# A change to a kernel

A Trainium2 kernel in Tile. Each change is traced through the code before it is run; then its result is given, and at the end why.

## The inputs

From the reference program:

~~~python
D_MODEL = 1024
BATCH = 1
SEQ = 512
DEPTH = 2
DEC_BATCH = 8
DEC_SEQ = 8
PAST_LEN = 256
PAGE_SIZE = 128
BRANCH_WIDTH = D_MODEL // 2
N_BRANCH = 3
S5_WIDTH = BRANCH_WIDTH
S5_GROUP = 16
S5_GROUPS = S5_WIDTH // S5_GROUP
S5_STATE = 64
FOX_HEAD_DIM = 64
FOX_HEADS = BRANCH_WIDTH // FOX_HEAD_DIM
FOX_WIDTH = FOX_HEADS * FOX_HEAD_DIM
Q_BLOCK = 128
SSD_WIDTH = BRANCH_WIDTH
SSD_HEAD_DIM = 64
SSD_HEADS = SSD_WIDTH // SSD_HEAD_DIM
SSD_GROUPS = 2
SSD_STATE = 128
SSD_CONV = 4
SSD_CHUNK = 128
SSD_CONV_DIM = SSD_WIDTH + 2 * SSD_GROUPS * SSD_STATE
D_IN = N_BRANCH * D_MODEL + S5_WIDTH + 3 * FOX_WIDTH + FOX_HEADS + SSD_WIDTH + SSD_CONV_DIM + SSD_HEADS
D_FF = ((8 * D_MODEL // 3 + 127) // 128) * 128
N_EXPERTS = 8
TOP_K = 2
D_FF_EXPERT = D_MODEL
N_DENSE = (DEPTH + 1) // 2
N_MOE = DEPTH // 2
ALPHA = (2 * DEPTH) ** 0.25
BETA = (8 * DEPTH) ** -0.25
LN_EPS = 1e-5
RMS_EPS = 1e-5
kernel_name = 'hybrid_s5_fox_ssd_decoder_step'
~~~

The reference program's inputs, by name, type and shape:

~~~text
x_prompt: float32 [1, 512, 1024]
x_sample: float32 [8, 8, 1024]
cache_k: float32 [2, 20, 128, 8, 64]
cache_v: float32 [2, 20, 128, 8, 64]
cache_logf: float32 [2, 20, 128, 8]
page_table: int32 [8, 2]
state_s5_re: float32 [2, 8, 32, 64]
state_s5_im: float32 [2, 8, 32, 64]
state_conv: float32 [2, 8, 3, 1024]
state_ssd: float32 [2, 8, 8, 64, 128]
w_in: float32 [2, 1024, 6672]
b_gate: float32 [2, 3, 1024]
b_fgate: float32 [2, 8]
s5_lam_re: float32 [2, 32, 64]
s5_lam_im: float32 [2, 32, 64]
s5_log_dt: float32 [2, 32]
s5_b_re: float32 [2, 32, 64, 16]
s5_b_im: float32 [2, 32, 64, 16]
s5_c_re: float32 [2, 32, 16, 64]
s5_c_im: float32 [2, 32, 16, 64]
s5_d: float32 [2, 512]
s5_w_glu: float32 [2, 512, 512]
s5_b_glu: float32 [2, 512]
ssd_conv_w: float32 [2, 4, 1024]
ssd_conv_b: float32 [2, 1024]
ssd_dt_bias: float32 [2, 8]
ssd_a_log: float32 [2, 8]
ssd_d: float32 [2, 8]
ssd_norm_w: float32 [2, 512]
w_branch_s5: float32 [2, 512, 1024]
w_branch_fox: float32 [2, 512, 1024]
w_branch_ssd: float32 [2, 512, 1024]
w_o: float32 [2, 1024, 1024]
ln1_g: float32 [2, 1024]
ln1_b: float32 [2, 1024]
ln2_g: float32 [2, 1024]
ln2_b: float32 [2, 1024]
ffn_w_gate: float32 [1, 1024, 2816]
ffn_w_up: float32 [1, 1024, 2816]
ffn_w_down: float32 [1, 2816, 1024]
moe_w_router: float32 [1, 1024, 8]
moe_b_router: float32 [1, 8]
moe_w_gate: float32 [1, 8, 1024, 1024]
moe_w_up: float32 [1, 8, 1024, 1024]
moe_w_down: float32 [1, 8, 1024, 1024]
~~~

## The kernel

This version passes the check below. Parts that the changes do not touch are left out, as marked.

~~~python
import math
from contextlib import ExitStack
import concourse.bass as bass
import concourse.tile as tile
from concourse import mybir
from concourse._compat import with_exitstack
F32 = mybir.dt.float32
F32R = mybir.dt.float32r
I32 = mybir.dt.int32
U32 = mybir.dt.uint32
AF = mybir.ActivationFunctionType
OP = mybir.AluOpType
AX = mybir.AxisListType
ET = mybir.EngineType
PSUM = bass.MemoryType.PSUM
DRAM = bass.MemoryType.DRAM
P = 128
D = 1024
NP_ = 512
NB, NS = 8, 8
T = NP_ + NB * NS
HF = T // 2
# ... lines 23 to 28 left out
NE, FE = 8, 1024
CAP = 192
FLAG, SLAG = 2, 1
@with_exitstack
def decoder_step(ctx, tc, A, O):
    nc = tc.nc
    act, dve, pool, pe, sp = nc.scalar, nc.vector, nc.gpsimd, nc.tensor, nc.sync
    consts = ctx.enter_context(tc.tile_pool(name="consts", bufs=1))
    wk = ctx.enter_context(tc.tile_pool(name="wk", bufs=2))
    ps = ctx.enter_context(tc.tile_pool(name="ps", bufs=1, space=PSUM))
    dr = ctx.enter_context(tc.tile_pool(name="dr", bufs=1, space=DRAM))
    xx = ctx.enter_context(ExitStack())
    xp_ = xx.enter_context(tc.tile_pool(name="xx", bufs=1))
    wp = xx.enter_context(tc.tile_pool(name="wp", bufs=2))
    ctx.enter_context(tc.manual_schedule(engines={ET.SP}))
    cur = {}
    def U(tag, shape, dt=F32, name="u"):
        return cur["pool"].tile(shape, dt, name=name, tag=tag, bufs=cur["bufs"][tag])
# ... lines 47 to 50 left out
    def phase(name, **bufs):
        st_ = ExitStack()
        cur["pool"] = st_.enter_context(tc.tile_pool(name=name, bufs=1, reuse_waits="tile"))
        cur["bufs"] = bufs
        return st_
    def W5(name="w"):
        return U("W", [P, 512], F32, name)
    def V5(name="v"):
        return wk.tile([P, 512], F32, name=name, tag="v5", bufs=4)
    def MM(n=HF, name="mm"):
        return ps.tile([P, 512], F32, name=name, tag="mm", bufs=2)
    def PX(name="px"):
        return ps.tile([P, 512], F32, name=name, tag="px", bufs=2)
    def PA(name="pa"):
        return ps.tile([P, 512], F32, name=name, tag="pa", bufs=1)
    def PF(name="pf"):
        return ps.tile([P, 512], F32, name=name, tag="pf", bufs=2)
    def P5(name="p5"):
        return ps.tile([P, 512], F32, name=name, tag="p5", bufs=1)
    def cp(out, in_):
        return act.activation(out, in_, AF.Copy)
    def mul(e, out, a, b):
        e.tensor_tensor(out, a, b, op=OP.mult)
    def add(e, out, a, b):
        e.tensor_tensor(out, a, b, op=OP.add)
    def sub(e, out, a, b):
        e.tensor_tensor(out, a, b, op=OP.subtract)
    def stt(out, a, s, b, op0, op1):
        dve.scalar_tensor_tensor(out, a, s, b, op0=op0, op1=op1)
    def split(hi, lo, src, scale=1.0):
# ... lines 81 to 87 left out
    def bc(ap, axis, n):
        u = ap.unsqueeze(axis)
        shp = list(u.shape)
        shp[axis] = n
        return u.to_broadcast(shp)
    def dexp(out, x, n):
        ki_ = wk.tile([P, 80], I32, name="eki", bufs=1)
        f = wk.tile([P, 3, 80], F32, name="ef", bufs=1)
# ... lines 96 to 107 left out
    pool.iota(jp, pattern=[[1, P]], base=0, channel_multiplier=-1)
# ... lines 109 to 115 left out
    ones = br[:, 0:P]
# ... lines 117 to 120 left out
    pool.iota(pidx, pattern=[[0, 1]], base=0, channel_multiplier=1)
# ... lines 122 to 126 left out
    pool.iota(lb, pattern=[[1, 8], [0, 8]], base=0, channel_multiplier=0)
# ... lines 128 to 140 left out
    pool.iota(e8, pattern=[[1, 8]], base=0, channel_multiplier=0)
# ... lines 142 to 144 left out
    tokid = consts.tile([P, 5], I32, name="tokid")
    pool.iota(tokid, pattern=[[P, 5]], base=0, channel_multiplier=1)
    dve.tensor_scalar(blkc, e8[:64], pb[:64], None, op0=OP.is_equal)
    qv = wk.tile([P, 512], I32, name="qv", tag="v5", bufs=4)[:64, 0:64]
    pool.iota(qv, pattern=[[8, 8], [1, 8]], base=0, channel_multiplier=-1)
# ... lines 150 to 154 left out
    eps = consts.tile([P, 2], F32, name="eps")
# ... lines 156 to 162 left out
    sp.dma_start(out=pgt, in_=pt_flat.unsqueeze(0).to_broadcast([P, 16]))
# ... lines 164 to 167 left out
        dve.tensor_tensor(t, t, pidx.to_broadcast([P, 16]), op=OP.add)
# ... lines 169 to 171 left out
    def tr(out, in_, n):
        pe.transpose(out, in_, ident[:n, :n])
    def load_x():
        xs = A["x_sample"].rearrange("b t d -> (b t) d")
        for i in range(5):
            n = P if i < 4 else 64
            src = A["x_prompt"][0, i * P:(i + 1) * P, :] if i < 4 else xs
            xt = U("A", [P, D], name="xt")
            sp.dma_start(out=xt[:n], in_=src)
            for k0 in (0, 4):
                pt = PX("xp")
                pv = pt.rearrange("p (k t) -> p k t", k=4)
# ... lines 184 to 187 left out
    WB = dict(pool=wp, wr=3, wh=4, wl=4)
    def wt_(shape, dt, tag):
        return WB["pool"].tile(shape, dt, name=tag, tag=tag, bufs=WB[tag])
    def wload(src, c0, ncol, kt):
        raw = wt_([P, 8, P], F32, "wr")
        sp.dma_start(out=raw[:, :kt, :ncol], in_=src[:, c0:c0 + ncol].rearrange("(k p) c -> p k c", p=P))
        return raw
    def wsplit(raw, ncol, kt):
        w = []
        for a in range(0, kt, 4):
            n = min(4, kt - a)
            hi = wt_([P, 4, P], F32R, "wh")
            lo = wt_([P, 4, P], F32R, "wl")
# ... lines 201 to 211 left out
    HS = (slice(0, HF), slice(HF, T))
    def colblocks(src, c0, ncol, kt, x, evac, by_half=False):
        for hs in (((0,), (1,)) if by_half else ((0, 1),)):
# ... lines 215 to 220 left out
    X = (xh, xl)
# ... lines 222 to 242 left out
    def s5_prep(l):
        e = dve
        lam = V5("lam")[:16, 0:256].rearrange("p (i n) -> p i n", i=2)
        for i, nm in enumerate(("s5_lam_re", "s5_lam_im")):
# ... lines 247 to 254 left out
        sp.dma_start(out=dl, in_=A["s5_d"][l].rearrange("(g c) -> g c", c=16))
        pt = P5()
# ... lines 257 to 266 left out
        lr, li, dt, th, mag, kf, r, rc, wv, sn, cs, ar, ai, nr, den, qr, qi, t1 = [sm[:, i] for i in range(18)]
# ... lines 268 to 285 left out
        for src, off, dst in ((r, 0.0, sn), (r, math.pi / 2, cs)):
# ... lines 287 to 322 left out
        for i, nm in enumerate(("s5_b_re", "s5_b_im")):
# ... lines 324 to 327 left out
        for i, nm in enumerate(("s5_c_re", "s5_c_im")):
# ... lines 329 to 331 left out
        pt = P5()
# ... lines 333 to 336 left out
        for i in range(2):
            t_ = V5("bbd").rearrange("p (g a c) -> p g a c", g=16, a=2)
# ... lines 339 to 342 left out
        for q in range(4):
# ... lines 344 to 347 left out
            t_ = t256[:, 0:4]
# ... lines 349 to 378 left out
            for a in range(2):
                g0 = a * 16 + q * 4
# ... lines 381 to 388 left out
    def s5_scan_and_out(l, us):
# ... lines 390 to 394 left out
        V = [UA([P, 16, 73], name=f"V{i}") for i in range(2)]
# ... lines 396 to 399 left out
        for i, nm in enumerate(("state_s5_re", "state_s5_im")):
# ... lines 401 to 409 left out
        for q in range(4):
            bm = UA([P, 4, 2, P], name="bmu")
            act.dma_start(out=bm, in_=BD[l][:, q * 4:q * 4 + 4])
            for i in range(2):
                pt = P5()
                pv = pt[:, :288].rearrange("p (g k) -> p g k", g=4)
# ... lines 416 to 449 left out
        for b in range(1, 8):
            C = [bc(V[i][:, :, 8 + b * 8], 2, 7) for i in range(2)]
# ... lines 452 to 485 left out
        for q in range(4):
# ... lines 487 to 489 left out
            for a in range(2):
# ... lines 491 to 493 left out
                pv = pt[:, :288].rearrange("p (g k) -> p g k", g=4)
# ... lines 495 to 537 left out
    class V2:
        def __init__(self, ts):
            self.ts = ts
# ... lines 541 to 546 left out
    prm = [consts.tile([P, 104], F32, name=f"prm{l}") for l in range(2)]
    tokp = [consts.tile([P, 32], F32, name=f"tokp{l}") for l in range(2)]
    R_BG, R_L1G, R_L1B, R_L2G, R_L2B, R_CW, R_CB, R_GLU, R_NW = 0, 24, 32, 40, 48, 56, 88, 96, 100
    def load_params(l):
        rows = V5("prow")[:104, 0:P]
        for nm, r0, n in (("b_gate", R_BG, 24), ("ln1_g", R_L1G, 8), ("ln1_b", R_L1B, 8), ("ln2_g", R_L2G, 8),
                          ("ln2_b", R_L2B, 8), ("ssd_conv_w", R_CW, 32), ("ssd_conv_b", R_CB, 8),
                          ("s5_b_glu", R_GLU, 4), ("ssd_norm_w", R_NW, 4)):
# ... lines 555 to 558 left out
        pt = PX()
# ... lines 560 to 565 left out
        for i, nm in enumerate(("b_fgate", "ssd_dt_bias", "ssd_a_log", "ssd_d")):
# ... lines 567 to 570 left out
    def mixer(l):
        w_in = A["w_in"][l]
        raw = wload_fd(w_in)
# ... lines 574 to 576 left out
        mm3(o, w, 8, X, HS, m=16)
        for h in range(2):
            cp(fd[:, HS[h]], o[h])
        pt = PX()
        pv = pt[:, :80].rearrange("p (i c) -> p i c", c=16)
# ... lines 582 to 613 left out
        pt = PX()
        for j0 in (0, 4):
# ... lines 616 to 629 left out
        colblocks(w_in, C_U, 512, 8, X, ev_u, by_half=(l == 1))
# ... lines 631 to 638 left out
    def dense(src, c0, kt, x, hs=(0, 1)):
# ... lines 640 to 643 left out
    def kqv(l, w_in):
# ... lines 645 to 653 left out
        for j in range(4):
            cs = slice(j * P, (j + 1) * P)
# ... lines 656 to 675 left out
    def fox(l):
# ... lines 677 to 682 left out
        pt = PF()
# ... lines 684 to 687 left out
        pt = PF()
# ... lines 689 to 694 left out
        def front(hp, h, i):
# ... lines 696 to 703 left out
            hs = slice((h % 2) * 64, (h % 2) * 64 + 64)
# ... lines 705 to 708 left out
            s_ = W5("s")
# ... lines 710 to 717 left out
        def back(hp, h, i, s_):
# ... lines 719 to 721 left out
            hs = slice((h % 2) * 64, (h % 2) * 64 + 64)
# ... lines 723 to 747 left out
    def fox_sample(l):
# ... lines 749 to 754 left out
        off = lambda i: bass.IndirectOffsetOnAxis(ap=pgi[l][:, i:i + 1], axis=0)
# ... lines 756 to 763 left out
        def front(bp):
# ... lines 765 to 770 left out
            for k in range(4):
                for h2 in range(2):
                    hs = slice(h2 * 64, h2 * 64 + 64)
# ... lines 774 to 778 left out
            sc = ptS[:, :320]
            for e in range(2):
                b = 2 * bp + e
                kpg = []
                for g in range(2):
                    t_ = SW("kpg")
# ... lines 785 to 787 left out
                for i in range(2):
# ... lines 789 to 793 left out
                    t_ = SW("kk")
# ... lines 795 to 797 left out
                for k in range(4):
                    pe.matmul(se[:, 0:256], lhsT=qb[:, k * P + e * 64:k * P + e * 64 + 64],
                              rhs=kk[k // 2][:, (k % 2) * 256:(k % 2) * 256 + 256], start=(k == 0), stop=False,
                              skip_group_check=True)
                pe.matmul(se[:, 0:128], lhsT=lx[:, 2 * e], rhs=strict, start=False, stop=False, skip_group_check=True)
                pe.matmul(se[:, 0:256], lhsT=lx[:, 2 * e + 1], rhs=br[:, 128:384], start=False, stop=False,
                          skip_group_check=True)
# ... lines 805 to 817 left out
            s_ = SW("ss")
# ... lines 819 to 822 left out
        def back(bp, r_):
            s_, vpg = r_
# ... lines 825 to 841 left out
            for h2 in range(2):
                hs = slice(h2 * 64, h2 * 64 + 64)
# ... lines 844 to 846 left out
    def conv(l, w_in):
        pr = prm[l]
# ... lines 849 to 851 left out
        def ev_x(j, h, o):
            if h == 0:
                xpt[j] = wk.tile([P, 603], F32, name="xp", tag="xp", bufs=4)
# ... lines 855 to 866 left out
            t_ = wk.tile([P, T], F32, name="cvt", tag="xp", bufs=4)
# ... lines 868 to 878 left out
        for j0 in (0, 4):
# ... lines 880 to 882 left out
            t_ = SW("cvo")
            cp(t_[:27], pt[:27])
            pool.dma_start(out=O[7][l, 0, :, j0 * P:j0 * P + 512], in_=t_[0:3])
            pool.dma_start(out=O[14][l].rearrange("b j c -> (b j) c")[:, j0 * P:j0 * P + 512], in_=t_[3:27])
    def ssd(l):
        lf = S["lf"]
        adt = wk.tile([P, 5, 8], F32, name="adt", bufs=1)
        mul(dve, adt, lf[:, :, 1, :], bc(tokp[l][:, 16:24], 1, 5))
        pt = PX()
        for i, m in enumerate((tri, strict, ones)):
# ... lines 893 to 895 left out
        pt = PX()
        for i, m in enumerate((tri_b, strict_b)):
# ... lines 898 to 900 left out
        hsrc = A["state_ssd"][l].rearrange("b (a h) p n -> a (h p) b n", h=2)
        h0s = [U("T", [P, 2, 8, P], name="h0s") for g in range(2)]
# ... lines 903 to 908 left out
        for i in range(5):
            n = P if i < 4 else 64
            ts = slice(i * P, i * P + n)
# ... lines 912 to 918 left out
            pt = PX()
            for j in range(4):
                tr(pt[:n, j * P:(j + 1) * P], XC(j), P)
            xd, xdd, bt, yt = SW("xd"), SW("xdd"), SW("bt"), SW("yt")
            mul(dve, v8(xd[:n]), v8(pt[:n]), bc(dt[:n, i], 2, 64))
            mul(dve, v8(yt[:n]), v8(pt[:n]), bc(tokp[l][:n, 24:32], 2, 64))
            mul(pool, v8(xdd[:n]), v8(xd[:n]), bc(es[:n], 2, 64))
            pt = PX()
            for g in range(2):
                tr(pt[:n, g * P:(g + 1) * P], XC(4 + g), P)
# ... lines 929 to 932 left out
            mul(dve, gm, pt[:n, 256:512].rearrange("p (g l) -> p g l", g=2)[:, :, :n], bc(mtri[:n, :n], 1, 2))
            yd = P5("yd")
            for g in range(2):
                ma = SW("ma")
                mav = ma[:n].rearrange("p (h s) -> p h s", h=4)[:, :, :n]
                mul(pool, mav, bc(mstr[:n, :n], 1, 4), bc(adt[:n, i, g * 4:g * 4 + 4], 2, n))
                pd = PX()
# ... lines 940 to 945 left out
                mul(dve, mtv, mtv, bc(gm[:, g], 1, 4))
# ... lines 947 to 950 left out
            if i:
# ... lines 952 to 959 left out
                mul(dve, v8(dx[:n]), v8(yo[:n]), bc(ea[:n], 2, 64))
                add(dve, yt[:n], yt[:n], dx[:n])
            pt = PX()
            ptv = pt.rearrange("p (j t) -> p j t", j=4)
            for j in range(4):
                tr(ptv[:, j, :n], yt[:n, j * P:(j + 1) * P], n)
# ... lines 966 to 968 left out
            if i < 4:
                pt = PX()
# ... lines 971 to 976 left out
                else:
                    mul(dve, v8(sn), v8(st), bc(ex[:, 2, i], 2, 64))
                    add(dve, sn, sn, pt)
                st = sn
            if i == 3:
                pt = PX()
                for j in range(4):
                    tr(pt[:, j * P:(j + 1) * P], st[:, j * P:(j + 1) * P], P)
                t_ = SW("sto")
                cp(t_, pt)
                pool.dma_start(out=O[8][l, 0].rearrange("(a h) p n -> (h p) a n", h=2),
# ... lines 988 to 994 stand in the diff
            t_ = wk.tile([P, HF], F32, name="zt_", tag="h288", bufs=4)
            act.activation(t_, o, AF.Tanh, scale=0.5)
            stt(t_, t_, 1.0, o, OP.add, OP.mult)
            y_ = y2[j // 2][:, j % 2, HS[h]]
            mul(dve, y_, y_, t_)
        colblocks(w_in, C_Z, 512, 8, X, ev_z)
        yh = [U("C", [P, 2, T], F32R, name=f"ysh{i}") for i in range(2)]
# ... lines 1002 to 1011 stand in the diff
            for j in range(4):
                y_ = y2[j // 2][:, j % 2, HS[h]]
                mul(dve, y_, y_, rs)
                nw = pr[:, R_NW + j:R_NW + j + 1]
                act.activation(yh[j // 2][:, j % 2, HS[h]], y_, AF.Copy, scale=nw)
                stt(yl[j // 2][:, j % 2, HS[h]], y_, nw, yh[j // 2][:, j % 2, HS[h]].bitcast(F32), OP.mult, OP.subtract)
        return YV(yh, yl)
    def ssd_sample(l, adt, XC, xdd, bt, yo, h0s):
        adx = SW("adx")
        pool.tensor_copy(adx[:64].rearrange("p (h d) -> p h d", h=8), bc(adt[:64, 4, :], 2, 64))
        pt = PX()
# ... lines 1023 to 1027 left out
        for g in range(2):
# ... lines 1029 to 1031 left out
            pool.tensor_copy(bass.AP(tensor=cm.tensor, offset=cm.offset, ap=[cm.ap[0], [72, 8], [1, 8]]),
                             XC(6 + g).rearrange("p (b t) -> p b t", b=8))
            bmks = []
            for bh in range(2):
                bmk = SW("bmk")
                mul(pool, bmk[:64].rearrange("p (b n) -> p b n", b=4), bc(bt[:64, g * P:(g + 1) * P], 1, 4),
                    bc(blkc[:, bh * 4:bh * 4 + 4], 2, P))
                bmks.append(bmk)
            for q in range(2):
                hp = 2 * g + q
                t_ = h0s[g][:, q]
                for b4 in range(2):
                    pt = PX()
                    for e in range(4):
                        tr(pt[:, e * P:(e + 1) * P], t_[:, 4 * b4 + e, :], P)
# ... lines 1047 to 1052 left out
                for bh in range(2):
                    pt = PX()
                    pe.matmul(pt, lhsT=xdd[:64, hp * P:(hp + 1) * P], rhs=bmks[bh][:64], start=True, stop=True)
                    hv = t_[:, bh * 4:bh * 4 + 4, :]
                    mul(dve, hv, hv, bc(eto[:, hp, bh * 4:bh * 4 + 4], 2, P))
                    add(dve, hv, hv, pt.rearrange("p (b n) -> p b n", b=4))
                act.dma_start(out=hdst[hp], in_=t_)
    def wload_fd(w_in):
        raw = wt_([P, 8, P], F32, "wr")
        for i, c in enumerate((C_FG, C_DT)):
            sp.dma_start(out=raw[:, :, i * 8:(i + 1) * 8], in_=w_in[:, c:c + 8].rearrange("(k p) c -> p k c", p=P))
        return raw
    def gated(l, br_, j, yv):
        w_in = A["w_in"][l]
        wb = A[("w_branch_s5", "w_branch_fox", "w_branch_ssd")[br_]][l]
        o = dense(w_in, br_ * 1024 + j * P, 8, X)
        t = []
        for h in range(2):
            t.append(wk.tile([P, HF], F32, name="gt", tag="h288", bufs=4))
            c0 = R_BG + br_ * 8 + j
            act.activation(t[h], o[h], AF.Tanh, scale=0.5, bias=prm[l][:, c0:c0 + 1])
        o = dense(wb, j * P, 4, yv)
        for h in range(2):
            stt(t[h], t[h], 1.0, o[h], OP.add, OP.mult)
        return t
    def merge5(l, yv):
        for j in range(8):
            t = gated(l, 0, j, yv)
            for h in range(2):
                act.dma_start(out=MD[l][j, :, HS[h]], in_=t[h])
    def merge(l, yf, ys, mhl):
        for j in range(8):
            m5 = wk.tile([P, T], F32, name="m5", tag="xp", bufs=4)
            pool.dma_start(out=m5, in_=MD[l][j])
            for br_, y in ((1, yf), (2, ys)):
                t = gated(l, br_, j, y)
                for h in range(2):
                    add(dve, m5[:, HS[h]], m5[:, HS[h]], t[h])
            for h in range(2):
                split(mhl[0][:, j, HS[h]], mhl[1][:, j, HS[h]], m5[:, HS[h]])
    def load_yf(l):
        yh, yl = [[U("C", [P, 2, T], F32R, name=f"yf{q}{i}") for i in range(2)] for q in "hl"]
        for j in range(4):
            t = wk.tile([P, T], F32, name="yft", tag="xp", bufs=4)
            pool.dma_start(out=t, in_=FD[l][j])
            split(yh[j // 2][:, j % 2], yl[j // 2][:, j % 2], t)
        return YV(yh, yl)
    def hilo(y):
        yh = [UA([P, 2, T], F32R, name=f"yh{i}") for i in range(2)]
        yl = [UA([P, 2, T], F32R, name=f"yl{i}") for i in range(2)]
        for i in range(2):
            for k in range(2):
                split(yh[i][:, k], yl[i][:, k], y[i][:, k])
        return YV(yh, yl)
    def xsum(h, j):
# ... lines 1108 to 1145 stand in the diff
        hq = {}
        def front(f, hs):
            wg = wsplit(wload(wg_, f * P, P, 8), P, 8)
            og = [MM()[:, :HF] for h in hs]
            mm3(og, wg, 8, X, [HS[h] for h in hs])
            wu = wsplit(wload(wu_, f * P, P, 8), P, 8)
            ou = [PF()[:, :HF] for h in hs]
            mm3(ou, wu, 8, X, [HS[h] for h in hs])
            if f not in hq:
                hq[f] = U("H", [P, 2, T], F32R, name="hq")
            for h, g_, u_ in zip(hs, og, ou):
                sg = wk.tile([P, HF], F32, name="sg", tag="h288", bufs=4)
                act.activation(sg, g_, AF.Silu)
                mul(dve, sg, sg, u_)
                split(hq[f][:, 0, HS[h]], hq[f][:, 1, HS[h]], sg)
        class HV:
            def __init__(self, p_, f0):
                self.p, self.f0 = p_, f0
            def __getitem__(self, key):
                p_, k, s_ = key
                return hq[self.f0 + k][p_, self.p, s_]
        r = None
        for c, (f0, f1) in enumerate(((0, 8), (8, 15), (15, NF))):
            lead = 3 if c == 0 else 0
            for h in range(2 if lead else 0):
                for f in range(lead):
                    front(f, (h,))
            for f in range(f0 + lead, f1):
                front(f, (0, 1))
            if r is None:
# ... lines 1176 to 1181 stand in the diff
                        b = min(a + 8, f1)
                        w = wsplit(wload(wd_[a * P:b * P], j * P, P, b - a), P, b - a)
                        mm3(o, w, b - a, (HV(0, a), HV(1, a)), [HS[h] for h in hs], st=(a == f0), sp_=(b == f1))
                    for h, o_ in zip(hs, o):
                        r_ = r[j // 2][:, j % 2, HS[h]]
                        if c == 0:
# ... lines 1188 to 1203 stand in the diff
        s5_prep(0)
# ... lines 1205 to 1241 stand in the diff
        ix = sc[:, 80:120].bitcast(U32).rearrange("p (a b) -> p a b", a=5)
        for i in range(5):
            dve.max(mx[:, i], L[:, i])
            dve.max_index(ix[:, i], mx[:, i], L[:, i])
        ef = sc[:, 120:130].rearrange("p (a b) -> p a b", a=2)
        dve.tensor_copy(ef, ix[:, :, 0:2].rearrange("p i c -> p c i"))
        oh = sc[:, 130:210].rearrange("p (a b c) -> p a b c", a=2, b=5)
        for c in range(2):
            dve.tensor_tensor(oh[:, c], bc(e8f, 1, 5), bc(ef[:, c], 2, 8), op=OP.is_equal)
            dve.memset(oh[64:, c, 4], 0.0)
        cnt = sc[:, 210:250].rearrange("p (a b) -> p a b", a=5)
        add(dve, cnt, oh[:, 0], oh[:, 1])
        ls = sc[:, 250:298].rearrange("p (a b) -> p a b", a=6)
        dve.memset(ls[:, 0], 0.0)
        for i in range(5):
            add(dve, ls[:, i + 1], ls[:, i], cnt[:, i])
        pt = PX()
        pe.matmul(pt[:, :40], lhsT=bef, rhs=cnt, start=True, stop=False)
        pe.matmul(pt[:, :40], lhsT=ones, rhs=ls[:, 0:5], start=False, stop=True)
        pe.matmul(pt[:, 64:72], lhsT=ones, rhs=ls[:, 5], start=True, stop=True)
        tmp = sc[:, 298:378].rearrange("p (a b c) -> p a b c", a=2, b=5)
        rp = sc[:, 378:388].rearrange("p (a b) -> p a b", a=2)
# ... lines 1264 to 1285 stand in the diff
        dexp(de, de, 5)
# ... lines 1287 to 1321 stand in the diff
            for q in range(2):
                tr(pv[:, q, 0:P], g0[:, (k + q) * P:(k + q + 1) * P], P)
                tr(pv[:, q, P:CAP], g1[:64, (k + q) * P:(k + q + 1) * P], 64)
            split(xe[:, k:k + 2, 0], xe[:, k:k + 2, 1], pv)
        def mm2(o, w, x):
            for k in range(8):
                h_, l_ = w[k // 4]
                xf = x[:, k].rearrange("p a t -> p (a t)")
                if k < 7:
                    pe.matmul(o, lhsT=h_[:, k % 4, :], rhs=xf, start=(k == 0), stop=False)
                pe.matmul(o[:, 0:CAP], lhsT=l_[:, k % 4, :], rhs=x[:, k, 0], start=False, stop=False,
                          skip_group_check=True)
            pe.matmul(o, lhsT=h_[:, 3, :], rhs=xf, start=False, stop=True)
        def both(o, name):
            t = wk.tile([P, CAP], F32, name=name, tag="h288", bufs=4)
            cp(t, o[:, CAP:2 * CAP])
            add(dve, t, t, o[:, 0:CAP])
            return t
        he = U("HE", [P, 8, 2, CAP], F32R, name="he")
        for f in range(8):
            wg = wsplit(wload(wg_, f * P, P, 8), P, 8)
            og = MM()[:, :2 * CAP]
            mm2(og, wg, xe)
            wu = wsplit(wload(wu_, f * P, P, 8), P, 8)
            ou = PF()[:, :2 * CAP]
            mm2(ou, wu, xe)
            g_ = both(og, "eg")
            act.activation(g_, g_, AF.Silu)
# ... lines 1350 to 1356 stand in the diff
            mm2(o, w, he)
            y_ = both(o, "ey")
            pt = PX()
            tr(pt[:, 0:P], y_[:, 0:P], P)
# ... lines 1361 to 1404 stand in the diff
            ag = wk.tile([P, 4], F32, name="ag")
# ... lines 1406 to 1428 stand in the diff
        's5_b_im', 's5_c_re', 's5_c_im', 's5_d', 's5_w_glu', 's5_b_glu', 'ssd_conv_w', 'ssd_conv_b', 'ssd_dt_bias',
        'ssd_a_log', 'ssd_d', 'ssd_norm_w', 'w_branch_s5', 'w_branch_fox', 'w_branch_ssd', 'w_o', 'ln1_g', 'ln1_b',
        'ln2_g', 'ln2_b', 'ffn_w_gate', 'ffn_w_up', 'ffn_w_down', 'moe_w_router', 'moe_b_router', 'moe_w_gate',
        'moe_w_up', 'moe_w_down']
_OUTS = [(1, 512, 1024), (8, 8, 1024), (2, 1, 512, 8, 64), (2, 1, 512, 8, 64), (2, 1, 512, 8), (2, 1, 32, 64),
         (2, 1, 32, 64), (2, 1, 3, 1024), (2, 1, 8, 64, 128), (2, 8, 8, 8, 64), (2, 8, 8, 8, 64), (2, 8, 8, 8),
         (2, 8, 32, 64), (2, 8, 32, 64), (2, 8, 3, 1024), (2, 8, 8, 64, 128)]
def kernel(**inputs):
    import numpy as _np
    import concourse.bacc as _bacc
# ... lines 1439 to 1447 left out
    outs = [nc.dram_tensor(f"out_{i}_dram", s, F32, kind="ExternalOutput").ap() for i, s in enumerate(_OUTS)]
# ... lines 1449 to 1452 left out
~~~

## The check

Each version is built for the chip and then run in the instruction-level simulator with its race detector on. The run must end, and the outputs must be finite and agree with the reference within bounds. A version can fail by a data race, a semaphore race, a deadlock, NaN or inf, wrong values, a read of memory that it has not written, or a refusal by the build. The simulator fills memory that was never written with NaN and refuses most reads of bytes that still belong to an earlier tile. Tile gives a tile its slot at its first write; tiles of one tag take their slots in the order in which the code first writes them, while other ready work may be reordered; a deadlock over slots is found when the kernel is built. The race detector takes semaphore waits and drains, with what follows from them, as order. Queue order serves between TensorE's matmuls and transposes, except in the row-tile case below; on another engine it does not order a compute instruction's write after an earlier compute instruction's read, whatever the distance. It also counts as data races, when nothing orders them, two engines on one PSUM bank and 32-partition quadrant, reads included; two matmuls from different row tiles of one tiling mode into one bank and quadrant; and two Pool instructions in which different Q7 cores both read or both write the same 16 partitions, the cores being counted from each operand's start partition. A wait on an engine's compute instruction covers its earlier compute instructions. Most reads of SBUF or PSUM bytes last written under another tensor's name are refused, padding included.

## Change 1, to the kernel above

~~~diff
--- before.py
+++ after.py
@@ -988,7 +988,7 @@
                                in_=t_.rearrange("p (a n) -> p a n", a=4))
     def gate_z(l, w_in):
         pr = prm[l]
-        y2 = [U("Y", [P, 2, T], name=f"y2{i}") for i in range(2)]
+        y2 = [U("M", [P, 2, T], name=f"y2{i}") for i in range(2)]
         for j in range(4):
             pool.dma_start(out=y2[j // 2][:, j % 2], in_=YS[l][j])
         def ev_z(j, h, o):
@@ -1002,10 +1002,15 @@
         yl = [U("C", [P, 2, T], F32R, name=f"ysl{i}") for i in range(2)]
         for h in range(2):
             pt = PX()
+            s2 = U("L", [P, HF], F32, name="lns2")
             for j in range(4):
                 sq = wk.tile([P, HF], F32, name="sq", tag="h288", bufs=4)
                 act.activation(sq, y2[j // 2][:, j % 2, HS[h]], AF.Square)
-                pe.matmul(pt[:, :HF], lhsT=ones, rhs=sq, start=(j == 0), stop=(j == 3))
+                if j == 0:
+                    pool.tensor_copy(s2, sq)
+                else:
+                    add(pool, s2, s2, sq)
+            pe.matmul(pt[:, :HF], lhsT=ones, rhs=s2, start=True, stop=True)
             rs = wk.tile([P, HF], F32, name="rs", tag="h288", bufs=4)
             act.activation(rs, pt[:, :HF], AF.Sqrt, scale=0.25 / 512, bias=eps[:, 0:1])
             dve.reciprocal(rs, rs)
@@ -1108,38 +1113,77 @@
         t = wk.tile([P, HF], F32, name="xsum", tag="h288", bufs=4)
         add(pool, t, xh[:, j, HS[h]].bitcast(F32), xl[:, j, HS[h]].bitcast(F32))
         return t
-    def norm(r, h, pr, g0, b0, ecol, out):
-        R = lambda j: r[j // 2][:, j % 2, HS[h]]
-        pm = PX()
-        for j in range(8):
-            pe.matmul(pm[:, :HF], lhsT=ones, rhs=R(j), start=(j == 0), stop=(j == 7))
-        pv = PX()
-        for j in range(8):
-            stt(R(j), pm[:, :HF], -1.0 / 1024, R(j), OP.mult, OP.add)
-            sq = wk.tile([P, HF], F32, name="sq", tag="h288", bufs=4)
-            act.activation(sq, R(j), AF.Square)
-            pe.matmul(pv[:, :HF], lhsT=ones, rhs=sq, start=(j == 0), stop=(j == 7))
-        rs = wk.tile([P, HF], F32, name="rs", tag="h288", bufs=4)
-        act.activation(rs, pv[:, :HF], AF.Sqrt, scale=1.0 / 1024, bias=eps[:, ecol:ecol + 1])
-        dve.reciprocal(rs, rs)
-        for j in range(8):
-            mul(dve, R(j), R(j), rs)
-            act.activation(R(j), R(j), AF.Identity, scale=pr[:, g0 + j:g0 + j + 1], bias=pr[:, b0 + j:b0 + j + 1])
-            out(j, h, R(j))
+    def psum_(e, tiles, t):
+        e.tensor_tensor(t, tiles[0], tiles[1], op=OP.add)
+        for x in tiles[2:]:
+            e.tensor_tensor(t, t, x, op=OP.add)
+    class Norm:
+        def __init__(self, r, h):
+            self.R = lambda j: r[j // 2][:, j % 2, HS[h]]
+            self.h, self.j = h, 0
+            if h:
+                self.pm = PX()
+            else:
+                self.s = U("L", [P, HF], F32, name="lns")
+        def ready(self, j):
+            R = self.R
+            if self.h:
+                lo, self.j = self.j, (max(j - 1, 0) if j < 7 else 8)
+                for k in range(lo, self.j):
+                    pe.matmul(self.pm[:, :HF], lhsT=ones, rhs=R(k), start=(k == 0), stop=(k == 7))
+            elif j == 1:
+                add(pool, self.s, R(0), R(1))
+            elif j > 1:
+                add(pool, self.s, self.s, R(j))
+        def finish(self, pr, g0, b0, ecol, out):
+            R, h = self.R, self.h
+            if h:
+                pm = self.pm
+            else:
+                pm = PX()
+                pe.matmul(pm[:, :HF], lhsT=ones, rhs=self.s, start=True, stop=True)
+                s2 = U("L", [P, HF], F32, name="lns2")
+            pv = PX()
+            for j in range(8):
+                stt(R(j), pm[:, :HF], -1.0 / 1024, R(j), OP.mult, OP.add)
+                sq = wk.tile([P, HF], F32, name="sq", tag="h288", bufs=4)
+                act.activation(sq, R(j), AF.Square)
+                if h:
+                    pe.matmul(pv[:, :HF], lhsT=ones, rhs=sq, start=(j == 0), stop=(j == 7))
+                elif j == 0:
+                    pool.tensor_copy(s2, sq)
+                else:
+                    add(pool, s2, s2, sq)
+            if not h:
+                pe.matmul(pv[:, :HF], lhsT=ones, rhs=s2, start=True, stop=True)
+            rs = wk.tile([P, HF], F32, name="rs", tag="h288", bufs=4)
+            act.activation(rs, pv[:, :HF], AF.Sqrt, scale=1.0 / 1024, bias=eps[:, ecol:ecol + 1])
+            dve.reciprocal(rs, rs)
+            for j in range(8):
+                mul(dve, R(j), R(j), rs)
+                g_, b_ = pr[:, g0 + j:g0 + j + 1], pr[:, b0 + j:b0 + j + 1]
+                if h and j % 2:
+                    dve.tensor_scalar(R(j), R(j), g_, b_, op0=OP.mult, op1=OP.add)
+                else:
+                    act.activation(R(j), R(j), AF.Identity, scale=g_, bias=b_)
+                out(j, h, R(j))
     def to_x(j, h, v):
         split(xh[:, j, HS[h]], xl[:, j, HS[h]], v)
-    def mixer_out(l, mhl, out):
+    def mixer_out(l, mhl, out, done):
         r = [U("C", [P, 2, T], name=f"r{i}") for i in range(4)]
         def ev(j, h, o):
             stt(r[j // 2][:, j % 2, HS[h]], xsum(h, j), 2 * ALPHA, o, OP.mult, OP.add)
         for h in range(2):
+            nrm = Norm(r, h)
             for j in range(8):
                 w = wsplit(wload(A["w_o"][l], j * P, P, 8), P, 8)
                 o = MM()[:, :HF]
                 mm3([o], w, 8, mhl, [HS[h]])
                 ev(j, h, o)
-            norm(r, h, prm[l], R_L1G, R_L1B, 1, out)
-        return r
+                nrm.ready(j)
+            nrm.finish(prm[l], R_L1G, R_L1B, 1, out)
+            if done:
+                done(r, h)
     def ffn():
         wg_, wu_, wd_ = A["ffn_w_gate"][0], A["ffn_w_up"][0], A["ffn_w_down"][0]
         NF = DFF // P
@@ -1176,6 +1220,7 @@
                 r = [U("R", [P, 2, T], name=f"rf{i}") for i in range(4)]
             last = f1 == NF
             for hs in (((0,), (1,)) if last else ((0, 1),)):
+                nrm = Norm(r, hs[0]) if last else None
                 for j in range(8):
                     o = [MM()[:, :HF] for h in hs]
                     for a in range(f0, f1, 8):
@@ -1188,16 +1233,18 @@
                             stt(r_, xsum(h, j), ALPHA, o_, OP.mult, OP.add)
                         else:
                             add(dve, r_, r_, o_)
+                    if last:
+                        nrm.ready(j)
                 if last:
-                    norm(r, hs[0], prm[0], R_L2G, R_L2B, 0, to_x)
+                    nrm.finish(prm[0], R_L2G, R_L2B, 0, to_x)
     MA = dict(A=7, K=4, S=12, T=2, W=8)
-    MB = dict(C=8, Y=2, M=8, W=3)
-    def mixer_end(l, out):
+    MB = dict(C=8, M=8, W=2, L=2, RW=1)
+    def mixer_end(l, out, done=None):
         yf = load_yf(l)
         ys = gate_z(l, A["w_in"][l])
         mhl = [V2([U("M", [P, 2, T], F32R, name=f"m{q}{i}") for i in range(4)]) for q in "hl"]
         merge(l, yf, ys, mhl)
-        return mixer_out(l, mhl, out)
+        mixer_out(l, mhl, out, done)
     load_params(0)
     with phase("mix0", **MA):
         load_x()
@@ -1205,37 +1252,62 @@
         mixer(0)
     with phase("mix0b", **MB):
         mixer_end(0, to_x)
-    with phase("ffn", A=5, H=10, R=4):
+    with phase("ffn", A=5, H=10, R=4, L=2):
         load_params(1)
         s5_prep(1)
         ffn()
     X1D = dr.tile([T, D], F32, name="X1D")
-    YB = dr.tile([NE * CAP, D], F32, name="YB")
+    X1C = dr.tile([T, D], F32, name="X1C")
+    YB = dr.tile([(NE - 1) * CAP, D], F32, name="YB")
+    YL = dr.tile([CAP, D], F32, name="YL")
     YO = dr.tile([NE * 2 * CAP, D], F32, name="YO")
     TL = dr.tile([NE * T, 1], I32, name="TL")
     M = {}
     def route_init():
-        z = wk.tile([P, 512], I32, name="tlz", tag="v5", bufs=4)[:, 0:36]
-        dve.memset(z, 0)
-        pool.dma_start(out=TL.rearrange("(p c) o -> p (c o)", p=P), in_=z)
+        M["wr"] = U("RW", [P, 8, 8], F32, name="rtw")
+        sp.dma_start(out=M["wr"], in_=A["moe_w_router"][0].rearrange("(k p) e -> p k e", p=P))
         brt = consts.tile([P, 8], F32, name="brt")
         sp.dma_start(out=brt, in_=A["moe_b_router"][0].unsqueeze(0).to_broadcast([P, 8]))
         M["brt"] = brt
+        M["rows"] = consts.tile([P, 3, 2, 5], I32, name="rrow")
+        M["wts"] = consts.tile([P, 4, 2, 5], F32, name="rwt")
+        M["tl"] = consts.tile([P, 2, 8], I32, name="rtl")
+        M["mci"] = consts.tile([P, 1], I32, name="rmci")
+        M["mrow"] = consts.tile([P, 5], I32, name="mrow")
+        M["mw"] = consts.tile([P, 5], F32, name="mw")
+    def route_half(r, h):
+        lg = wk.tile([P, T], F32, name="lg", tag="xp", bufs=4)
+        M["lg", h] = lg
+        o = MM()[:8, :HF]
+        for k in range(8):
+            pe.matmul(o, lhsT=M["wr"][:, k], rhs=r[k // 2][:, k % 2, HS[h]], start=(k == 0), stop=(k == 7))
+        cp(lg[:8, :HF], o)
+        if h:
+            route(r)
+        for i in ((0, 1), (2, 3, 4))[h]:
+            n = P if i < 4 else 64
+            t_ = U("C", [P, D], name="x1t")
+            for j0 in (0, 4):
+                pt = PF()
+                for j in range(4):
+                    k = j0 + j
+                    tr(pt[:n, j * P:(j + 1) * P], r[k // 2][:, k % 2, i * P:i * P + n], P)
+                cp(t_[:n, j0 * P:j0 * P + 512], pt[:n])
+            for d_ in (X1D, X1C):
+                act.dma_start(out=d_[i * P:i * P + n], in_=t_[:n])
     def route(r):
-        raw = wload(A["moe_w_router"][0], 0, 8, 8)
-        lg = wk.tile([P, T], F32, name="lg", tag="xp", bufs=4)
-        for h in range(2):
-            o = MM()[:8, :HF]
-            for k in range(8):
-                pe.matmul(o, lhsT=raw[:, k, :8], rhs=r[k // 2][:, k % 2, HS[h]], start=(k == 0), stop=(k == 7))
-            cp(lg[:8, HS[h]], o)
+        sc = U("C", [P, 432], name="rsc")
         pt = PX()
-        sc = W5("rsc")
         L = sc[:, 0:40].rearrange("p (a b) -> p a b", a=5)
         dve.memset(L, 0.0)
+        lg = wk.tile([P, T], F32, name="lga", tag="xp", bufs=4)
+        cp(lg[:8, 256:288], M["lg", 0][:8, 256:288])
+        cp(lg[:8, 288:384], M["lg", 1][:8, 0:96])
         for i in range(5):
             n = P if i < 4 else 64
-            tr(pt[:n, i * 8:(i + 1) * 8], lg[:8, i * P:i * P + n], 8)
+            src = M["lg", 0][:8, i * P:i * P + n] if i < 2 else lg[:8, 256:384] if i == 2 else \
+                M["lg", 1][:8, i * P - HF:i * P - HF + n]
+            tr(pt[:n, i * 8:(i + 1) * 8], src, 8)
         add(dve, L[:, 0:4], pt[:, 0:32].rearrange("p (i e) -> p i e", i=4), bc(M["brt"], 1, 4))
         add(dve, L[:64, 4], pt[:64, 32:40], M["brt"][:64])
         mx = sc[:, 40:80].rearrange("p (a b) -> p a b", a=5)
@@ -1264,22 +1336,38 @@
         for c in range(2):
             mul(dve, tmp[:, c], pt[:, :40].rearrange("p (i e) -> p i e", i=5), oh[:, c])
         dve.tensor_reduce(rp.rearrange("p c i -> p (c i)"), tmp.rearrange("p c i e -> p (c i) e"), axis=AX.X, op=OP.add)
-        rows = consts.tile([P, 3, 2, 5], I32, name="rrow")
-        wts = consts.tile([P, 3, 2, 5], F32, name="rwt")
+        oht = U("W", [P, 2, 5, 8], F32R, name="oht")
+        tokf = sc[:, 420:425]
+        dve.tensor_copy(tokf, tokid)
+        for c in range(2):
+            mul(dve, oht[:, c], oh[:, c], bc(tokf, 2, 8))
+        io = U("W", [P, CAP], F32, name="io")
+        pool.iota(io.bitcast(I32), pattern=[[1, CAP]], base=0, channel_multiplier=0)
+        pool.tensor_copy(io, io.bitcast(I32))
+        pl = PX()
+        n_ = 0
+        for c in range(2):
+            for i in range(5):
+                s_ = wk.tile([P, CAP], F32R, name="rsel", tag="h288", bufs=4)
+                (dve, dve)[i % 2].tensor_scalar(s_, io, rp[:, c, i:i + 1], None, op0=OP.is_equal)
+                pe.matmul(pl[:, 0:8], lhsT=s_[:, 0:P], rhs=oht[:, c, i], start=(n_ == 0), stop=False,
+                          skip_group_check=True)
+                pe.matmul(pl[:CAP - P, 8:16], lhsT=s_[:, P:CAP], rhs=oht[:, c, i], start=False, stop=(n_ == 9),
+                          skip_group_check=True)
+                n_ += 1
+        tl = M["tl"]
+        dve.tensor_copy(tl[:, 0], pl[:, 0:8])
+        dve.tensor_copy(tl[:CAP - P, 1], pl[:CAP - P, 8:16])
+        mc = sc[:, 425:426]
+        dve.tensor_reduce(mc, pt[:, 64:72], axis=AX.X, op=OP.max)
+        dve.tensor_copy(M["mci"], mc)
+        rows, wts = M["rows"], M["wts"]
         tq = sc[:, 400:410].rearrange("p (a b) -> p a b", a=2)
         stt(rows[:, 0], ef, float(T), rp, OP.mult, OP.add)
         dve.tensor_scalar(wts[:, 1], rp, float(CAP), None, op0=OP.is_lt)
         dve.tensor_scalar(wts[:, 2], rp, float(CAP), None, op0=OP.is_ge)
-        dve.tensor_scalar(tq, rp, CAP - 1.0, None, op0=OP.min)
-        stt(rows[:, 1], ef, float(CAP), tq, OP.mult, OP.add)
         dve.tensor_scalar(tq, rp, float(-CAP), 0.0, op0=OP.add, op1=OP.max)
         stt(rows[:, 2], ef, 2.0 * CAP, tq, OP.mult, OP.add)
-        row = rows[:, 0]
-        mc = consts.tile([P, 1], F32, name="rmc")
-        dve.tensor_reduce(mc, pt[:, 64:72], axis=AX.X, op=OP.max)
-        mci = consts.tile([P, 1], I32, name="rmci")
-        dve.tensor_copy(mci, mc)
-        M["maxcnt"] = mci
         wt = wts[:, 0]
         de = sc[:, 410:415]
         sub(dve, de, mx[:, :, 1], mx[:, :, 0])
@@ -1287,35 +1375,30 @@
         dve.tensor_scalar(wt[:, 0], de, 1.0, None, op0=OP.add)
         dve.reciprocal(wt[:, 0], wt[:, 0])
         mul(dve, wt[:, 1], de, wt[:, 0])
-        for q in (1, 2):
-            mul(dve, wts[:, q], wts[:, q], wt)
-        for c in range(2):
-            for i in range(5):
-                n = P if i < 4 else 64
-                pool.indirect_dma_start(out=TL, out_offset=bass.IndirectOffsetOnAxis(ap=row[:n, c, i:i + 1], axis=0),
-                                        in_=tokid[:n, i:i + 1], in_offset=None)
-        for i in range(5):
-            n = P if i < 4 else 64
-            for j0 in (0, 4):
-                pt = PX()
-                for j in range(4):
-                    k = j0 + j
-                    tr(pt[:n, j * P:(j + 1) * P], r[k // 2][:, k % 2, i * P:i * P + n], P)
-                t_ = W5("x1t")
-                cp(t_[:n], pt[:n])
-                pool.dma_start(out=X1D[i * P:i * P + n, j0 * P:j0 * P + 512], in_=t_[:n])
-        tl = consts.tile([P, 2, 8], I32, name="rtl")
-        tlv = TL.rearrange("(e s) o -> s (e o)", e=NE)
-        pool.dma_start(out=tl[:, 0], in_=tlv[0:P])
-        pool.dma_start(out=tl[:64, 1], in_=tlv[P:CAP])
-        M.update(rows=rows, wts=wts, tl=tl)
-    def expert(e, c, tl0, tl1, dst, r0):
-        wg_, wu_, wd_ = A["moe_w_gate"][0, e], A["moe_w_up"][0, e], A["moe_w_down"][0, e]
-        xe = U("XE", [P, 8, 2, CAP], F32R, name="xe")
-        g0, g1 = U("G", [P, D], name="g0"), U("G", [P, D], name="g1")
+        mul(dve, wts[:, 2], wts[:, 2], wt)
+        mul(dve, wt, wts[:, 1], wt)
+        dve.tensor_scalar(wts[:, 3], ef, NE - 1.0, None, op0=OP.is_equal)
+        mul(dve, wts[:, 3], wts[:, 3], wts[:, 1])
+        sub(dve, wts[:, 1], wts[:, 1], wts[:, 3])
+        mul(dve, tq, rp, wts[:, 3])
+        add(dve, tq[:, 0], tq[:, 0], tq[:, 1])
+        dve.tensor_copy(M["mrow"], tq[:, 0])
+        stt(tq, ef, float(CAP), rp, OP.mult, OP.add)
+        mul(dve, tq, tq, wts[:, 1])
+        dve.tensor_copy(rows[:, 1], tq)
+        mul(dve, wts[:, 1], wts[:, 1], wt)
+        mul(dve, wts[:, 3], wts[:, 3], wt)
+        add(dve, M["mw"], wts[:, 3, 0], wts[:, 3, 1])
+    def gather(tl0, tl1, tag="G"):
+        g0, g1 = U(tag, [P, D], name="g0"), U(tag, [P, D], name="g1")
         pool.indirect_dma_start(out=g0, out_offset=None, in_=X1D, in_offset=bass.IndirectOffsetOnAxis(ap=tl0, axis=0))
         pool.indirect_dma_start(out=g1[:64], out_offset=None, in_=X1D,
                                 in_offset=bass.IndirectOffsetOnAxis(ap=tl1, axis=0))
+        return g0, g1
+    def expert(e, g, dst, r0):
+        wg_, wu_, wd_ = A["moe_w_gate"][0, e], A["moe_w_up"][0, e], A["moe_w_down"][0, e]
+        xe = U("XE", [P, 8, 2, CAP], F32R, name="xe")
+        g0, g1 = g
         for k in range(0, 8, 2):
             pt = PX()
             pv = pt[:, :2 * CAP].rearrange("p (k t) -> p k t", k=2)
@@ -1350,7 +1433,7 @@
             u_ = both(ou, "eu")
             mul(dve, g_, g_, u_)
             split(he[:, f, 0], he[:, f, 1], g_)
-        y0, y1 = U("G", [P, D], name="y0"), U("G", [P, D], name="y1")
+        y0, y1 = U("YT", [P, D], name="y0"), U("YT", [P, D], name="y1")
         for j in range(8):
             w = wsplit(wload(wd_, j * P, P, 8), P, 8)
             o = MM()[:, :2 * CAP]
@@ -1361,44 +1444,61 @@
             tr(pt[:64, P:2 * P], y_[:, P:CAP], P)
             cp(y0[:, j * P:(j + 1) * P], pt[:, 0:P])
             dve.tensor_copy(y1[:64, j * P:(j + 1) * P], pt[:64, P:2 * P])
-        pool.dma_start(out=dst[bass.ds(r0, P)], in_=y0)
-        pool.dma_start(out=dst[bass.ds(r0 + P, CAP - P)], in_=y1[:64])
+        act.dma_start(out=dst[bass.ds(r0, P)], in_=y0)
+        act.dma_start(out=dst[bass.ds(r0 + P, CAP - P)], in_=y1[:64])
     def overflow():
-        cnt = nc.values_load(M["maxcnt"][0:1, 0:1], min_val=0, max_val=T)
+        cnt = nc.values_load(M["mci"][0:1, 0:1], min_val=0, max_val=T)
         with tc.If(cnt > CAP):
+            z = U("CX", [P, D], name="tlz")[:, 0:36].bitcast(I32)
+            dve.memset(z, 0)
+            pool.dma_start(out=TL.rearrange("(p c) o -> p (c o)", p=P), in_=z)
+            for c in range(2):
+                for i in range(5):
+                    n = P if i < 4 else 64
+                    off = bass.IndirectOffsetOnAxis(ap=M["rows"][:n, 0, c, i:i + 1], axis=0)
+                    pool.indirect_dma_start(out=TL, out_offset=off, in_=tokid[:n, i:i + 1], in_offset=None)
             with tc.For_i(0, NE) as e:
                 for c in range(2):
                     ti = wk.tile([P, 2], I32, name="ti", bufs=1)
                     r0 = e * T + (c + 1) * CAP
                     pool.dma_start(out=ti[:, 0:1], in_=TL[bass.ds(r0, P)])
                     pool.dma_start(out=ti[:64, 1:2], in_=TL[bass.ds(r0 + P, CAP - P)])
-                    expert(e, c + 1, ti[:, 0:1], ti[:64, 1:2], YO, e * (2 * CAP) + c * CAP)
+                    expert(e, gather(ti[:, 0:1], ti[:64, 1:2], "CX"), YO, e * (2 * CAP) + c * CAP)
             for i in range(5):
                 n = P if i < 4 else 64
-                xt = U("G", [P, D], name="cx")
+                xt = U("CX", [P, D], name="cx")
                 sp.dma_start(out=xt[:n], in_=X1D[i * P:i * P + n])
                 for c in range(2):
-                    gt = U("G", [P, D], name="cg")
+                    gt = U("CX", [P, D], name="cg")
                     pool.indirect_dma_start(out=gt[:n], out_offset=None, in_=YO,
                                             in_offset=bass.IndirectOffsetOnAxis(ap=M["rows"][:n, 2, c, i:i + 1], axis=0))
                     act.activation(gt[:n], gt[:n], AF.Copy, scale=M["wts"][:n, 2, c, i:i + 1])
                     stt(xt[:n], gt[:n], 1.0 / ALPHA, xt[:n], OP.mult, OP.add)
-                sp.dma_start(out=X1D[i * P:i * P + n], in_=xt[:n])
-    def combine():
-        gb = [U("G", [P, D], name=f"lnb{i}") for i in range(2)]
-        for i, nm in enumerate(("ln2_g", "ln2_b")):
-            sp.dma_start(out=gb[i], in_=A[nm][1].unsqueeze(0).to_broadcast([P, D]))
-        row, wt = M["rows"][:, 1], M["wts"][:, 1]
+                sp.dma_start(out=X1C[i * P:i * P + n], in_=xt[:n])
+    def combine_start():
+        rows, wts = M["rows"], M["wts"]
         for i in range(5):
             n = P if i < 4 else 64
-            xt = U("G", [P, D], name="cx")
-            sp.dma_start(out=xt[:n], in_=X1D[i * P:i * P + n])
+            M["cx", i] = xt = U("CX", [P, D], name="cx")
+            act.dma_start(out=xt[:n], in_=X1C[i * P:i * P + n])
             act.activation(xt[:n], xt[:n], AF.Copy, scale=ALPHA)
             for c in range(2):
                 gt = U("G", [P, D], name="cg")
                 pool.indirect_dma_start(out=gt[:n], out_offset=None, in_=YB,
-                                        in_offset=bass.IndirectOffsetOnAxis(ap=row[:n, c, i:i + 1], axis=0))
-                stt(xt[:n], gt[:n], wt[:n, c, i:i + 1], xt[:n], OP.mult, OP.add)
+                                        in_offset=bass.IndirectOffsetOnAxis(ap=rows[:n, 1, c, i:i + 1], axis=0))
+                act.activation(gt[:n], gt[:n], AF.Copy, scale=wts[:n, 1, c, i:i + 1])
+                add(pool, xt[:n], xt[:n], gt[:n])
+    def combine():
+        lb_ = U("XE", [P, 2, D], name="lnb")
+        for i, nm in enumerate(("ln2_g", "ln2_b")):
+            act.dma_start(out=lb_[:, i], in_=A[nm][1].unsqueeze(0).to_broadcast([P, D]))
+        for i in range(5):
+            n = P if i < 4 else 64
+            xt = M["cx", i]
+            gt = U("G", [P, D], name="cg")
+            pool.indirect_dma_start(out=gt[:n], out_offset=None, in_=YL,
+                                    in_offset=bass.IndirectOffsetOnAxis(ap=M["mrow"][:n, i:i + 1], axis=0))
+            stt(xt[:n], gt[:n], M["mw"][:n, i:i + 1], xt[:n], OP.mult, OP.add)
             bs = wk.tile([P, 2, 6], F32, name="bs")
             for c in range(2):
                 dve.bn_stats(bs[:n, c], xt[:n, c * 512:(c + 1) * 512])
@@ -1406,23 +1506,33 @@
             dve.bn_aggr(ag[:n, 0:2], bs[:n])
             act.activation(ag[:n, 2:3], ag[:n, 1:2], AF.Sqrt, bias=eps[:n, 0:1])
             dve.reciprocal(ag[:n, 2:3], ag[:n, 2:3])
-            dve.tensor_scalar(xt[:n], xt[:n], ag[:n, 0:1], ag[:n, 2:3], op0=OP.subtract, op1=OP.mult)
-            mul(dve, xt[:n], xt[:n], gb[0][:n])
-            add(dve, xt[:n], xt[:n], gb[1][:n])
+            stt(ag[:n, 3:4], ag[:n, 0:1], -1.0, ag[:n, 2:3], OP.mult, OP.mult)
+            act.activation(xt[:n], xt[:n], AF.Identity, scale=ag[:n, 2:3], bias=ag[:n, 3:4])
+            for c in range(2):
+                cs = slice(c * 512, c * 512 + 512)
+                mul((dve, pool)[c], xt[:n, cs], xt[:n, cs], lb_[:n, 0, cs])
+                add((dve, pool)[c], xt[:n, cs], xt[:n, cs], lb_[:n, 1, cs])
             o = O[0][0, i * P:(i + 1) * P] if i < 4 else O[1].rearrange("b t d -> (b t) d")
             sp.dma_start(out=o, in_=xt[:n])
-    route_init()
     with phase("mix1", **MA):
         mixer(1)
     with phase("mix1b", **MB):
-        r = mixer_end(1, lambda j, h, v: None)
-        route(r)
+        route_init()
+        mixer_end(1, lambda j, h, v: None, route_half)
     xx.close()
-    with phase("moe", XE=2, HE=2, G=8):
-        WB.update(pool=cur["pool"], wr=5, wh=10, wl=10)
+    mw = ctx.enter_context(tc.tile_pool(name="moew", bufs=1))
+    WB.update(pool=mw, wr=5, wh=10, wl=10)
+    with phase("moe", XE=2, HE=2, G=4, YT=2, CX=5):
+        tls = lambda e: (M["tl"][:, 0, e:e + 1], M["tl"][:64, 1, e:e + 1])
+        nxt = gather(*tls(0))
+        overflow()
         for e in range(NE):
-            expert(e, 0, M["tl"][:, 0, e:e + 1], M["tl"][:64, 1, e:e + 1], YB, e * CAP)
-        overflow()
+            g = nxt
+            if e < NE - 1:
+                nxt = gather(*tls(e + 1))
+            else:
+                combine_start()
+            expert(e, g, *((YB, e * CAP) if e < NE - 1 else (YL, 0)))
         combine()
 _INS = ['x_prompt', 'x_sample', 'cache_k', 'cache_v', 'cache_logf', 'page_table', 'state_s5_re', 'state_s5_im',
         'state_conv', 'state_ssd', 'w_in', 'b_gate', 'b_fgate', 's5_lam_re', 's5_lam_im', 's5_log_dt', 's5_b_re',
~~~

### Trace

**Step 1. Hunks in order.**
- gate_z: `y2` moves from tag Y to M. The squares are summed by Pool into `s2` (new tag L), and one matmul replaces four.
- norm becomes class Norm. h=0 sums through Pool in L tiles, and h=1 accumulates in a `PX` bank spread over the loop.
- mixer_out and ffn call `ready` and `finish`. `done` is called per half.
- MB becomes C=8, M=8, W=2, L=2, RW=1. ffn gains L=2.
- New DRAM tensors X1C and YL appear, and YB holds 7 experts.
- route_half and route: `lg` is held per half, `rsc` is in C, and token lists are built by one-hot matmuls into `pl`. New constants are rows, wts[4], tl, mci, mrow, mw.
- gather is split from expert. y0/y1 use YT, with stores on act.
- overflow moves to the front and uses CX. combine_start and combine read YB and YL.
- Weights sit in pool moew. The moe phase is XE=2, HE=2, G=4, YT=2, CX=5.

**Step 2. Tag M in gate_z.** Can `y2` block `mhl`? First writes in M are y20, y21, then mh0, ml0 (merge j=0), mh1, ml1 (j=2), mh2, ml2 (j=4), mh3, ml3 (j=6). That is ten tiles in eight slots. The last pair needs y20 and y21 free, and their last read is the `stt(yl[...])` of gate_z, which depends on nothing in merge. No cycle. Tag C holds yf 4, ysh 2, ysl 2 = 8. `r` takes four of these back after merge has read yf.

**Step 3. Tag L.** gate_z writes lns2 for h=0 and h=1. mixer_out h=0 then writes lns (at j=1) and lns2. Each is dead after its single matmul, so two slots suffice. In ffn only lns and lns2 exist. j=0 does `pool.tensor_copy(s2, sq)` and later trips add, so s2 is never read unwritten. Operands are all SBUF, which Pool may access.

**Step 4. Norm.ready, h=1.** self.j starts at 0. j=0 gives 0, j=1 gives 0, j=2 gives 1 (k=0, start), j=3 gives 2 (k=1), j=6 gives 5 (k=4), j=7 gives 8 (k=5,6,7, stop). All eight k are covered once. For h=0, j=1 writes s = R0+R1, and j=2..7 add the rest. The bank `pm` stays open across the loop. Does another PX need arise meanwhile? The loop uses MM only, and pv is the second of two PX slots. `done(r, 0)` runs before the first ready of h=1 and uses MM and PF. The group in `pm` has its bank alone, so no foreign start clears its bits.

**Step 5. finish.** `dve.tensor_scalar(R(j), R(j), g_, b_, ...)` takes two fp32 [P,1] scalars, which is legal, and gives the same affine as the Identity activation. pm is read by DVE only after its stop.

**Step 6. route_half.** HF=288. lg0 and lg1 are written in [:8, :288]. lga is filled 256:288 from lg0 and 288:384 from lg1[0:96]. Transposes: i=0,1 read lg0 0:256; i=2 reads lga 256:384; i=3 reads lg1 96:224; i=4 reads lg1 224:288, n=64. All are written, and the tokens are right. xp holds three of four slots. x1t for h=0 covers tokens 0..255, which lie inside half 0. In h=1, i=2 needs 256..287 from half 0 and the rest from half 1, both finished. C holds r 4, two x1t, rsc, and later x1t reuse. With rsc and the three x1t of h=1 beside r it can fill, 8 of 8, but each x1t frees after its stores, so nothing blocks.

**Step 7. Router PSUM.** `pt` (transposes), `pt` (counts), then `pl`. pl takes the first one's slot after the L adds. Counts 64:72 are read later by `mc`, with no further PX written. For pl, the first matmul starts over all 128 partitions at columns 0:8. By the Trainium skill's PSUM page this clears the bits of the whole bank on those quadrants. Does `pl[:64, 8:16]` with start=False add to stale data? Its bits are clear, so its first write overwrites and the other nine add. Both matmuls are on TensorE, where queue order serves. The DVE reads cover exactly 0:8 on all partitions and 8:16 on 64.

**Step 8. Values of the list.** `s_` is 1 where io equals rp, and oht is the one-hot times token id (at most 575, ten bits, so a reduced fp32r mantissa should hold it, though the Trainium skill does not give that width). Rank r of expert e has one token, so the sum is that id. Empty ranks give 0. Partitions 64 and up for i=4 have oh zeroed. Ranks at or above 192 match nothing. io is 192 wide and converted in place by Pool after the iota, on the same partitions. oht is [P,5,8] against `bc(tokf, 2, 8)`, the same shape. W's slot is 768 B, with two tiles. sc uses up to 426 of 432.

**Step 9. Weights and rows.** wts2 is multiplied by wt before wt is masked. wts3 = (ef==7)·(rp<CAP), and wts1 loses it. mrow = rp where wts3 is 1, else 0, and only one choice can be 7. rows1 = (ef·192+rp)·flag, at most 6·192+191 = 1343, within YB's 1344 rows. rows0 is written and is used by overflow. mw is the sum of the two wts3 products. Nothing is read before its write.

**Step 10. moe slots.** gather(0) takes two G slots. overflow allocates only CX in its block (z, gathers, cx, cg), so the held G pair cannot starve it. Trip e=0: gather(1) takes slots 3,4. Trip e=1: gather(2) needs expert 0's transposes, issued earlier. Trip e=7: combine_start needs five CX, all held, and exactly five exist. Its ten cg pass through expert 6's two released G slots while expert 7 holds the other pair. Each cg ends with the Pool add, independent of expert 7. combine_start waits for YB from experts 0 to 6, and expert 7 writes YL only. No cycle.

**Step 11. DRAM.** All 1344 YB rows and all 192 YL rows are written, padding slots included (token 0). Thus a zero weight meets finite data. overflow updates X1C, not X1D, after the block's own gathers. combine_start reads X1C afterwards, and Tile orders DRAM tiles. TL is zeroed within the block before its scatter.

**Step 12. Space.** moe: 24576+24576+16384+8192+20480 = 94208; weights 61440; together 155648 B. v5, xp and h288 of wk are 8192+9728+4608. The sum of these is about 178 KB, before the other tags of wk and the constants, under 208 KiB. MB shrinks. ffn grows by 2304 B and stays below the mixer phase.

**Step 13. combine.** lnb is 8192 B in a 12288 B XE slot, expert 6's. Identity with scale rstd and bias -mean·rstd equals the old form. `(dve, pool)[c]` act on SBUF from partition 0 in disjoint halves.

**Step 14. Weighing.** No fault was found. The riskiest new access is `pl[:CAP - P, 8:16]` without a start. It is closed by the first `start=(n_ == 0)` matmul on 128 partitions of that bank. Next is the G pair held across the If, closed by `gather(..., "CX")` inside. The remaining doubt is build behaviour in the conditional and the moved weight pool. The forecast is a pass.

Verdict before the run: it passes the check (chance of passing: 77 in 100).

### Result

The version passed the check.

## Why change 1 passed

A near version deadlocked:

~~~text
DeadlockException: Deadlock detected!
Tile tlz_22706 (needed by I-22705, BassTileConditionalBlock from kernel.py::1451) is waiting for a slot of tag 'G' of pool 'moe' (bufs=4); only 2 of that tag's slots are held (by g0_22683, g1_22684), but this control-flow block can't start until as many are free as its body uses.
If the tiles on a line above must be live at the same time, raise bufs= for their tag or give some of them another tag.
  line 1559, in kernel: with _tile.TileContext(nc, schedule_with_timeline_sim=True) as tc:
~~~

From that version to this one:

~~~diff
--- before.py
+++ after.py
@@ -1129,5 +1129,5 @@
             R = self.R
             if self.h:
-                lo, self.j = self.j, (j - 1 if j < 7 else 8)
+                lo, self.j = self.j, (max(j - 1, 0) if j < 7 else 8)
                 for k in range(lo, self.j):
                     pe.matmul(self.pm[:, :HF], lhsT=ones, rhs=R(k), start=(k == 0), stop=(k == 7))
@@ -1390,6 +1390,6 @@
         mul(dve, wts[:, 3], wts[:, 3], wt)
         add(dve, M["mw"], wts[:, 3, 0], wts[:, 3, 1])
-    def gather(tl0, tl1):
-        g0, g1 = U("G", [P, D], name="g0"), U("G", [P, D], name="g1")
+    def gather(tl0, tl1, tag="G"):
+        g0, g1 = U(tag, [P, D], name="g0"), U(tag, [P, D], name="g1")
         pool.indirect_dma_start(out=g0, out_offset=None, in_=X1D, in_offset=bass.IndirectOffsetOnAxis(ap=tl0, axis=0))
         pool.indirect_dma_start(out=g1[:64], out_offset=None, in_=X1D,
@@ -1450,5 +1450,5 @@
         cnt = nc.values_load(M["mci"][0:1, 0:1], min_val=0, max_val=T)
         with tc.If(cnt > CAP):
-            z = U("G", [P, D], name="tlz")[:, 0:36].bitcast(I32)
+            z = U("CX", [P, D], name="tlz")[:, 0:36].bitcast(I32)
             dve.memset(z, 0)
             pool.dma_start(out=TL.rearrange("(p c) o -> p (c o)", p=P), in_=z)
@@ -1464,11 +1464,11 @@
                     pool.dma_start(out=ti[:, 0:1], in_=TL[bass.ds(r0, P)])
                     pool.dma_start(out=ti[:64, 1:2], in_=TL[bass.ds(r0 + P, CAP - P)])
-                    expert(e, gather(ti[:, 0:1], ti[:64, 1:2]), YO, e * (2 * CAP) + c * CAP)
+                    expert(e, gather(ti[:, 0:1], ti[:64, 1:2], "CX"), YO, e * (2 * CAP) + c * CAP)
             for i in range(5):
                 n = P if i < 4 else 64
-                xt = U("G", [P, D], name="cx")
+                xt = U("CX", [P, D], name="cx")
                 sp.dma_start(out=xt[:n], in_=X1D[i * P:i * P + n])
                 for c in range(2):
-                    gt = U("G", [P, D], name="cg")
+                    gt = U("CX", [P, D], name="cg")
                     pool.indirect_dma_start(out=gt[:n], out_offset=None, in_=YO,
                                             in_offset=bass.IndirectOffsetOnAxis(ap=M["rows"][:n, 2, c, i:i + 1], axis=0))
~~~

The place most likely to break is `overflow()`, now issued while `nxt = gather(*tls(0))` holds two tiles. The message gives the deciding rule: a control-flow block cannot start until as many slots of a tag are free as its body has still to take.

In the near version `z`, the inner `gather`, `cx` and `cg` all drew on tag G, with `bufs=4`. `g0_22683` and `g1_22684` held two. Their readers are the transposes of expert 0, issued after the block. The block waited for slots that only later code could free, and the build stopped.

Here `gather(..., tag="G")` takes a tag, the call inside the loop passes `"CX"`, and `z`, `cx` and `cg` use `U("CX", ...)`. The body therefore takes no G slot. It takes CX and `ti` of `wk`, and through `expert` also XE, HE, YT, the weight tags, h288 of `wk` and the PSUM tags mm, pf and px. No tile of CX, XE, HE, YT or `ti` is live yet: `combine_start` fills CX only at e = 7, and expert 0 follows the block. The weight pool `mw` is opened just before the phase, so none of its tiles is live either, and no tile of h288, mm, pf or px written before the block is read after it. The other line that differs, `max(j - 1, 0)`, is a separate repair that the message does not concern: without it, `ready(1)` at h=1 issues a matmul on `R(-1)`, in `mixer_out` a part of `r` that is not yet written. All five CX slots are free when the block starts, and free again for the five `cx` tiles of `combine_start`.

On a chip. No chip run of this version is shown, and a pass in the simulator leaves that open.

The trace in hindsight. Step 10 decided it, and step 14 named the G pair across the If only second, behind the `pl` access. Step 10 has one false clause: "overflow allocates only CX in its block". The block calls `expert`, so it also takes XE, HE, YT, weight tiles, h288 tiles, PSUM tiles and the wk tile `ti`; the conclusion stands because nothing issued later must free any of those. The rule of the message, that the block needs its slots free before it starts, was not stated there.

Step 1 calls rows, tl and mci new constants, but the old `route` already held them as `rrow`, `rtl` and `rmci`; only mrow and mw are new, and wts is widened from three to four. Step 12's "stays below the mixer phase" rests partly on tile sizes that are not printed. The result settles space, the fp32r width of step 8 for these token ids, and the doubts about the conditional and the moved weight pool. Whether the run entered the overflow branch is not shown.

To carry over. When a prefetch is moved ahead of a Tile `If` or loop, list every tag that its body uses, called helpers included, and check that no tile held across the block, and released only by later code, takes slots that the body needs.
